# A change to a kernel

A Trainium2 kernel in Tile. Each change is traced through the code before it is run; then its result is given, and at the end why.

## The inputs

From the reference program:

~~~python
D_MODEL = 1024
BATCH = 1
SEQ = 1024
DEPTH = 1
CHUNK = 64
Q_BLOCK = 128
HEAD_DIM = 64
FOX_HEADS = 8
DSA_HEADS = 8
IDX_HEADS = 8
IDX_DIM = 32
TOPK_MAX = 256
ROPE_THETA = 500000.0
ROPE_FRACTION = 4
D_FF = 2816
N_SUBLAYERS = 3
NORM_EPS = 1e-6
FOX_WIDTH = FOX_HEADS * HEAD_DIM
DSA_WIDTH = DSA_HEADS * HEAD_DIM
IN_SIZES = (FOX_WIDTH, FOX_WIDTH, FOX_WIDTH, FOX_HEADS, DSA_WIDTH, HEAD_DIM, HEAD_DIM, IDX_HEADS * IDX_DIM, IDX_DIM, IDX_HEADS, D_MODEL, D_MODEL)
D_IN = sum(IN_SIZES)
kernel_name = 'hybrid_fox_dsa_macaron_block'
_drawn_inputs = setup_inputs
def setup_inputs(seed: int = 0) -> dict:
    key = jax.random.key(seed)
    ks = jax.random.split(key, 24)
    L = DEPTH
    def nrm(k, shape, fan_in, gain=1.0):
        return jax.random.normal(k, shape, jnp.float32) * (gain * fan_in ** -0.5)
    x = jax.random.normal(ks[0], (BATCH, SEQ, D_MODEL), jnp.float32)
    c = jax.random.normal(ks[1], (BATCH, D_MODEL), jnp.float32)
    offsets = jax.random.randint(ks[2], (BATCH, 1), 0, 1024) * CHUNK
    positions = (offsets + jnp.arange(SEQ, dtype=jnp.int32)[None, :]).astype(jnp.int32)
    ada_w = nrm(ks[3], (L, D_MODEL, 3 * N_SUBLAYERS * D_MODEL), D_MODEL, 0.5)
    ada_b = 0.02 * jax.random.normal(ks[4], (L, 3 * N_SUBLAYERS * D_MODEL), jnp.float32)
    norm_g = 1.0 + 0.05 * jax.random.normal(ks[5], (L, N_SUBLAYERS, D_MODEL), jnp.float32)
    ffn1_w1 = nrm(ks[6], (L, D_MODEL, D_FF), D_MODEL)
    ffn1_w3 = nrm(ks[7], (L, D_MODEL, D_FF), D_MODEL)
    ffn1_w2 = nrm(ks[8], (L, D_FF, D_MODEL), D_FF)
    w_in = nrm(ks[9], (L, D_MODEL, D_IN), D_MODEL)
    fox_f_bias = 2.0 + 0.1 * jax.random.normal(ks[10], (L, FOX_HEADS), jnp.float32)
    fox_qk_g = 1.0 + 0.05 * jax.random.normal(ks[11], (L, 2, HEAD_DIM), jnp.float32)
    dsa_qk_g = 1.0 + 0.05 * jax.random.normal(ks[12], (L, 2, HEAD_DIM), jnp.float32)
    w_br_fox = nrm(ks[13], (L, FOX_WIDTH, D_MODEL), FOX_WIDTH)
    w_br_dsa = nrm(ks[14], (L, DSA_WIDTH, D_MODEL), DSA_WIDTH)
    w_out = nrm(ks[15], (L, D_MODEL, D_MODEL), D_MODEL)
    ffn2_w1 = nrm(ks[16], (L, D_MODEL, D_FF), D_MODEL)
    ffn2_w3 = nrm(ks[17], (L, D_MODEL, D_FF), D_MODEL)
    ffn2_w2 = nrm(ks[18], (L, D_FF, D_MODEL), D_FF)
    return {'x': x, 'c': c, 'positions': positions, 'ada_w': ada_w, 'ada_b': ada_b,
            'norm_g': norm_g, 'ffn1_w1': ffn1_w1, 'ffn1_w3': ffn1_w3, 'ffn1_w2': ffn1_w2,
            'w_in': w_in, 'fox_f_bias': fox_f_bias, 'fox_qk_g': fox_qk_g, 'dsa_qk_g': dsa_qk_g,
            'w_br_fox': w_br_fox, 'w_br_dsa': w_br_dsa, 'w_out': w_out,
            'ffn2_w1': ffn2_w1, 'ffn2_w3': ffn2_w3, 'ffn2_w2': ffn2_w2}
def setup_inputs(seed=0):
    import zlib
    import numpy as np
    out = dict(_drawn_inputs(seed))
    spreads = {}
    factors = {'ada_b': 3.705, 'norm_g': 4.454, 'fox_f_bias': 64.0, 'fox_qk_g': 8.0, 'dsa_qk_g': 8.0}
    for name, (base, spread) in spreads.items():
        noise = np.random.default_rng([zlib.crc32(name.encode()), seed]).standard_normal(out[name].shape)
        drawn = base * np.exp(spread * noise) if base else spread * noise
        out[name] = jnp.asarray(drawn.astype(out[name].dtype))
    for name, factor in factors.items():
        out[name] = (out[name] * factor).astype(out[name].dtype)
    return out
~~~

## The kernel

This version passes the check below. Parts that the changes do not touch are left out, as marked.

~~~python
from contextlib import ExitStack
import numpy as np
import concourse.bass as bass
import concourse.tile as tile
from concourse import mybir
F32 = mybir.dt.float32
F32R = mybir.dt.float32r
BF16 = mybir.dt.bfloat16
U32 = mybir.dt.uint32
I32 = mybir.dt.int32
U16 = mybir.dt.uint16
AF = mybir.ActivationFunctionType
# ... lines 13 to 17 left out
T = 1024
FF = 2816
NF = FF // 128
H = 512
EPS = 1e-6
BIG = 1e30
# ... lines 24 to 31 left out
def split(k, hi, lo, src, act=True):
# ... lines 33 to 48 left out
    for _ in range(3):
# ... lines 50 to 52 left out
class SquareSum:
    def __init__(self, k, eng=None):
        self.k, self.acc, self.eng = k, None, eng or k.nc.gpsimd
    def add(self, x):
        nc = self.k.nc
        sq = t512(self.k, name="nsq" if self.acc else "nacc")
        nc.scalar.activation(sq, x, AF.Square)
        if self.acc:
            self.eng.tensor_add(self.acc, self.acc, sq)
        else:
            self.acc = sq
def norm_rms(k, acc, tmp, ptile):
    nc = k.nc
    ps = ptile()
    for b in range(4):
        nc.tensor.matmul(ps[:, b:b + 1], acc[:, b * 128:b * 128 + 128], k.ones_col, start=True, stop=True)
    return norm_root(k, ps[:, 0:4], tmp)
# ... lines 70 to 75 left out
def norm_spread(k, r, ptile):
    rb = ptile()
    for b in range(4):
        k.nc.tensor.matmul(rb[:, b * 128:b * 128 + 128], r[:, b:b + 1].to_broadcast([128, 128]), k.ident,
                           start=True, stop=True)
    return rb
def norm_apply(k, s, hf, x, rb, cs=range(8)):
    nc = k.nc
    if cs[0] == 0:
        k.hh[hf], k.hl[hf] = [], []
    u = {}
    def scaled(c):
        u[c] = t512(k, name="nt")
        nc.vector.tensor_mul(u[c], x[c][hf], rb)
    scaled(cs[0])
    for c in cs:
        if c + 1 in cs:
            scaled(c + 1)
        t = u[c]
        nc.scalar.activation(t, t, AF.Identity, scale=k.A[:, s * 8 + c:s * 8 + c + 1],
                             bias=k.mod[:, 3 * s * 8 + c:3 * s * 8 + c + 1])
        a, b = k.h_tile(hf), k.h_tile(hf)
        split(k, a, b, t)
        k.hh[hf].append(a)
        k.hl[hf].append(b)
class Ring:
    def __init__(self, *pools):
        self.split = [(p, n) for p, n, _ in pools for _ in range(n)]
        self.raws = [(p, n) for p, _, n in pools for _ in range(n)]
        self.i = self.j = 0
    def raw(self):
        p, n = self.raws[self.j % len(self.raws)]
        self.j += 1
        return p.tile([128, D], F32, tag="wr", name="wr", bufs=n)
    def pair(self):
        p, n = self.split[self.i % len(self.split)]
        self.i += 1
        return tuple(p.tile([128, D], F32R, tag=t, name=t, bufs=n) for t in ("wh", "wl"))
def load_w(k, src, n):
    nc = k.nc
    raw = k.w.raw()
    nc.sync.dma_start(raw[:, :n], src)
    hi, lo = k.w.pair()
    nc.scalar.activation(hi[:, :n], raw[:, :n], AF.Copy)
    k.lo_eng.tensor_sub(lo[:, :n], raw[:, :n], hi[:, :n].bitcast(F32))
    return hi, lo
def t512(k, dt=F32, name="t", home="c"):
    p, tag, n = k.homes[home]
    return p.tile([128, H], dt, tag=tag, name=name, bufs=n)
class Halves:
    def __init__(self, k, pool, halves, engines):
        self.k, self.pool, self.halves, self.engines, self.n = k, pool, halves, engines, 0
    def split(self, src):
        nc = self.k.nc
        hi, lo = (self.pool.tile([128, H], F32R, tag=t, name=t, bufs=self.halves) for t in ("wh", "wl"))
        nc.scalar.activation(hi, src, AF.Copy)
        self.engines[self.n % len(self.engines)].tensor_sub(lo, src, hi.bitcast(F32))
        self.n += 1
        return hi, lo
    def raw(self, src, i, home="c", name="wr"):
        t = t512(self.k, name=name, home=home)
        self.k.nc.sync.dma_start(t, src[:, i * H:i * H + H])
        return t
def part4(w, c):
    s = slice(c % 4 * 128, c % 4 * 128 + 128)
    return w[c // 4][0][:, s], w[c // 4][1][:, s]
def proj_t(k, ps, w, hf):
    hi, lo = w
    for c in range(8):
        cs = slice(c * 128, c * 128 + 128)
# ... lines 146 to 152 stand in the diff
        hi, lo = w[c // 2] if len(w) == 4 else w[c]
        j = c % 2 * n if len(w) == 4 else 0
        cs = slice(j, j + n)
        mm3(k, ps, k.hh[hf][c][:, o:o + 128], k.hl[hf][c][:, o:o + 128], hi[:, cs], lo[:, cs], c == 0, c == 7)
# ... lines 157 to 164 left out
def rope_tables(k, pos_i, room, inv_t):
# ... lines 166 to 169 left out
    nc.vector.tensor_copy(pf, pos_i)
# ... lines 171 to 177 left out
    for rnd, step in enumerate((4096.0, 1.0, 1.0)):
# ... lines 179 to 213 left out
NA = 432
# ... lines 215 to 219 left out
    nc.vector.tensor_reduce(v, sq, axis=AX.X, op=ALU.add)
# ... lines 221 to 230 left out
def small_parts(k, p, tmp, ps_t):
# ... lines 232 to 234 left out
    sq = tmp.tile([128, T], F32, tag="ir", name="dksq", bufs=2)[:, 0:512]
# ... lines 236 to 288 left out
    for h0 in (0, 2, 4, 6):
# ... lines 290 to 320 left out
def topk(k, tmp):
# ... lines 322 to 328 left out
    for qb in qbs:
# ... lines 330 to 333 left out
        lo, hi = s16[:, :, 0], s16[:, :, 1]
        hs[qb], ls[qb] = (tmp.tile([128, n], U16, name=f"tk{x}{qb}") for x in "hl")
        a = tmp.tile([128, T], U16, tag="tka", name="tka", bufs=1)[:, :n]
        nc.vector.tensor_scalar(a, hi, 32768.0, 65535.0, op0=ALU.is_ge, op1=ALU.mult)
# ... lines 338 to 391 left out
        nc.vector.tensor_scalar(y, s, t, BIG, op0=ALU.is_lt, op1=ALU.mult)
# ... lines 393 to 398 left out
def group(k, src, n, ptile, wide, done, weight=1.9):
# ... lines 400 to 409 left out
    for i in range(4):
        hi, lo = next(src)
        for tk in range(8):
# ... lines 413 to 415 left out
            for c in range(2):
                hh, hl = (t[hf][2 * i + c][:, o:o + 128] for t in (k.hh, k.hl))
                cs = slice(c * n, c * n + n)
# ... lines 419 to 424 left out
def squares(k, tmp, v, t, tk):
    sq = tmp.tile([128, 512], F32, tag="fsq", name="fsq", bufs=1)
# ... lines 427 to 429 left out
def fox_group(k, p, tmp, src, pr, ptile, wide=False):
# ... lines 431 to 433 left out
    def done(tk, ps):
        nc.scalar.activation(t[:, tk, :], ps[:, :384], AF.Copy)
        if tk % 2:
            later(k, 1, lambda: squares(k, tmp, v, t, tk))
# ... lines 438 to 441 left out
def dq_group(k, p, tmp, src, g, ptile, weight):
# ... lines 443 to 445 left out
    def done(tk, ps):
        nc.scalar.activation(t[:, tk, :], ps[:, :256], AF.Copy)
        if tk % 2:
            later(k, 1, lambda: squares(k, tmp, v, t, tk))
# ... lines 450 to 466 left out
class Ahead:
    def __init__(self, k, parts, n):
        self.k, self.parts, self.q, self.n = k, list(parts), [], n
        self.fill(n)
    def fill(self, n):
# ... lines 472 to 500 left out
def q_stacks(k, src, gain, ps_t):
    nc = k.nc
    out = [k.ap0.tile([128, T], F32R, tag="qs", name="qs", bufs=4) for _ in range(2)]
    for hf in range(2):
# ... lines 505 to 508 left out
        for h in range(2):
            own, oth = slice(h * 64, h * 64 + 64), slice(64 - h * 64, 128 - h * 64)
            hi, lo = out[h][own, sl], out[h][oth, sl]
# ... lines 512 to 545 left out
def att_scores(k, p, hd, j, ps2):
    nc = k.nc
    pr = []
    for qb in (2 * j, 2 * j + 1):
# ... lines 550 to 553 left out
        for i in range(n):
            o = ps[:, i * 512:i * 512 + m]
            last = hd.diag and i == n - 1
# ... lines 557 to 570 left out
def att_values(k, p, hd, j, pr, ps_t, ps_y):
    nc = k.nc
    py = ps_y()
# ... lines 574 to 583 left out
    last = None
    for g in range(j + 1):
        pt = ps_t(F32)
        if g == j:
            hi, lo = k.pz[k.pz_i % len(k.pz)]
            k.pz_i += 1
            pairs, sl = ((1, 1, 1), (2, 0, 0), (3, 0, 1)), slice(128, 512)
        else:
            hi = p.tile([128, H], F32R, tag="pth", name="pth", bufs=3)
            lo = p.tile([128, H], F32R, tag="ptl", name="ptl", bufs=3)
            pairs, sl = ((0, 0, 0), (1, 0, 1), (2, 1, 0), (3, 1, 1)), slice(0, 512)
# ... lines 595 to 602 left out
        last = (g, hi, lo)
# ... lines 604 to 655 left out
        for hi, hd in enumerate(heads):
# ... lines 657 to 664 left out
        for _ in prep:
            pass
    yield from att_values(k, p, *pend, ps_t, ps_y)
class ModHalf:
    def __init__(self, k, i, h, bank):
        self.k, self.i, self.h, self.bank, self.raws, self.n = k, i, h, bank, [], 0
# ... lines 671 to 676 left out
    def add(self, n=1):
        k, nc = self.k, self.k.nc
        for kc in range(self.n, self.n + n):
            c = k.cond[:, kc:kc + 1]
            if kc == 0:
                self.acc = t512(k, name="macc")
                nc.vector.tensor_scalar(self.acc, self.raws[0], c, None, op0=ALU.mult)
            else:
                nc.vector.scalar_tensor_tensor(self.acc, self.raws[kc], c, self.acc, op0=ALU.mult, op1=ALU.add)
        self.n += n
    def columns(self):
        t = self.bank()
        for b in range(4):
            self.k.nc.tensor.matmul(t[:, b:b + 1], self.acc[:, b * 128:b * 128 + 128], self.k.ones_col, start=True, stop=True)
        mod_done(self.k, self.i, t, 4 * self.h, 4)
# ... lines 692 to 704 left out
    def steps(self, d_row):
        k, nc = self.k, self.k.nc
        for n in range(8):
            self.load(n + 2)
            self.add()
            yield
        hi, lo = (t512(k, F32R, "mh") for _ in range(2))
        split(k, hi, lo, self.acc)
        for _ in range(10):
            yield
        t = self.bank()
        for j, m in enumerate((hi, lo)):
            nc.tensor.matmul(t[0:1, :], k.ones_r, m, start=j == 0, stop=j == 1)
        r = t512(k, name="mrow")
        nc.scalar.activation(r[0:1, :], t[0:1, :], AF.Copy)
        yield
        d = d_row[self.i][self.h]
        nc.sync.dma_start(d, r[0:1, :])
        yield
        cols = k.c.tile([128, 4], F32, tag="mcol", name="mcol", bufs=2)
        nc.sync.dma_start(cols, d.rearrange("o (b p) -> p (o b)", p=128))
        yield
        mod_done(k, self.i, cols, 4 * self.h, 4)
def side_by_side(gens):
    gens, on, n = list(gens), [], 0
    while gens or on:
        if gens and n % 8 == 0:
            on.append(gens.pop(0))
        for g in list(on):
            if next(g, on) is on:
                on.remove(g)
        n += 1
        yield
# ... lines 738 to 747 left out
PAIRS = NF // 2
class Operands:
    def __init__(self, k, s, x):
        self.k, self.s, self.x, self.rb = k, s, x, [None, None]
        k.B = {n: [] for n in ("b11", "b21", "b22", "t1", "t2", "t3", "t4")}
# ... lines 753 to 755 left out
    def pair(self, name, src, shift=None, home="c"):
# ... lines 757 to 763 left out
        k.B[name].append((a, b))
    def scale(self, c, hf):
        t, i = self.x[c][hf], self.s * 8 + c
        self.k.nc.vector.scalar_tensor_tensor(t, t, self.k.A[:, i:i + 1], self.rb[hf], op0=ALU.mult, op1=ALU.mult)
    def block(self, c):
        self.scale(c, 0)
        self.pair("b11" if c < 4 else "b21", self.x[c][0], self.shift(c), "h0")
    def first(self):
        for c0 in (0, 4):
            for c in range(4):
                self.block(c0 + c)
            yield
    def second(self):
# ... lines 777 to 779 left out
        nc.vector.tensor_sub(d, k.mod[:, i + 4:i + 8], k.mod[:, i:i + 4])
        t2, t3 = [], []
        def sums(c):
            t3.append(t512(k, name="t3"))
            t2.append(t512(k, name="t2"))
            nc.vector.tensor_sub(t3[c], x[c + 4][1], x[c][1])
            nc.vector.tensor_add(t2[c], x[c][0], t3[c])
            self.pair("t2", t2[c], self.shift(c + 4), "h1")
# ... lines 788 to 797 stand in the diff
            nc.vector.tensor_sub(x[c + 4][0], x[c + 4][0], t2[c])
        yield
        for c in range(4):
            nc.vector.tensor_sub(x[c][1], x[c][1], x[c][0])
# ... lines 802 to 804 left out
            self.pair("t4", x[c + 4][0])
        yield
        for c in range(4):
            self.pair("b22", x[c + 4][1], self.shift(c + 4))
# ... lines 809 to 819 stand in the diff
                (self.a11, self.a12)[h][m] = self.wq.raw(self.w13[self.i, :, m], h, home)
    def load2(self):
        for m in range(2):
            self.a21[m], self.a22[m] = (self.wq.raw(self.w13[self.i + PAIRS, :, m], h) for h in range(2))
    def sum32(self, eng):
        sub = eng.tensor_sub
        for m in range(2):
            sub(self.a21[m], self.a11[m], self.a21[m])
            self.s2[m] = t512(self.k, name="s2")
            sub(self.s2[m], self.a22[m], self.a21[m])
    def sum14(self, eng):
        for m in range(2):
            eng.tensor_add(self.a11[m], self.a11[m], self.s2[m])
# ... lines 833 to 838 stand in the diff
        s = slice(c * 128, c * 128 + 128)
        mm3(self.k, ps, w[0][:, s], w[1][:, s], *self.k.B[b][c], c == 0, c == 3)
    def product(self, src, b):
        if self.opened:
            return self.opened.pop(0)
        w, ps = self.weight(src), self.bank()
        for c in range(4):
            self.block(ps, w, b, c)
        return ps
    def tile(self):
        return t512(self.k, name="z")
    def store(self, n, t):
# ... lines 851 to 856 stand in the diff
            nc.vector.tensor_add(out, ps, t)
            return out
        def result(m, j, t):
            if m == 0:
# ... lines 861 to 867 stand in the diff
        for m in range(2):
            u[m] = tile()
            nc.scalar.activation(u[m], product(self.a11[m], "b11"), AF.Copy)
            yield
        for m in range(2):
            result(m, "b11", plus(tile(), product(self.a12[m], "b21"), u[m]))
            yield
        for m in range(2):
            plus(u[m], product(self.s2[m], "t2"), u[m])
            yield
        for m in range(2):
            v[m] = plus(tile(), product(self.a21[m], "t3"), u[m])
            yield
        for m in range(2):
            ps = product(self.a11[m], "t1")
# ... lines 883 to 885 left out
        for m in range(2):
            result(m, "b21", plus(v[m], product(self.a22[m], "t4"), v[m]))
            yield
        for m in range(2):
            result(m, "b12", plus(u[m], product(self.a12[m], "b22"), u[m]))
            if m == 1:
# ... lines 892 to 894 left out
                nc.vector.tensor_sub(g["b12"], g["b12"], g["b11"])
                store("t1", g["b12"])
                t2 = tile()
                nc.vector.tensor_add(t2, g["b11"], t)
# ... lines 899 to 903 left out
def up_all(k, pairs, head, order, steps, ahead, extra, again=False):
    nc = k.nc
    order = order + [(i, n) for i in range(head) for n in range(4, 14)] + [(i, n) for i in range(head, PAIRS) for n in range(14)]
    def stores(last):
        while k.stores and (last or k.stores[0][0] <= k.up_step):
            _, d, t = k.stores.pop(0)
# ... lines 910 to 933 stand in the diff
class Down:
    ORDER = (("a11", "b11", None), ("a12", "b21", "s3"), ("s2", "t2", "s2"), ("a11", "t3", "s1"), ("a22", "t4", "s4"),
             ("a21", "t1", None), ("a12", "b22", None))
    LEAD = 6
    def __init__(self, k, s, w2, wq, bank, d_g, homes, x_in, done):
        self.k, self.s, self.w2, self.wq, self.bank, self.d_g, self.done = k, s, w2, wq, bank, d_g, done
        self.a = {n: [None] * PAIRS for n in ("a11", "a12", "a21", "a22", "s2")}
# ... lines 941 to 947 stand in the diff
    def loads(self, upto):
        while self.loaded < min(upto, 7 * PAIRS):
            p, q = divmod(self.loaded, PAIRS)
            for n in (("a11",), ("a12", "a21"), ("a22",), (), (), (), ())[p]:
                self.load_a(n, q)
            t = self.g[p, q] = t512(self.k, name="g")
            self.k.nc.sync.dma_start(t, self.d_g[q, OPERANDS.index(self.ORDER[p][1])])
            for n, m in {0: [(q - 5, 0)] if q >= 5 else [], 2: [(q, 1)], 3: [(4 + q, 1), (4 + q, 0)]}.get(p, []):
                if n < (4 if p < 3 else 8):
                    t = self.x[n][m] = t512(self.k, name="xc")
                    self.x_in(t, n, m)
            self.loaded += 1
    def sum(self, n, q):
        a, nc = {m: t[q] for m, t in self.a.items()}, self.k.nc
        if n == "s3":
            nc.vector.tensor_sub(a["a11"], a["a11"], a["a21"])
        elif n == "s2":
            t = self.a["s2"][q] = t512(self.k, name="s2")
            nc.vector.tensor_sub(t, a["a22"], a["a11"])
        elif n == "s1":
            nc.vector.tensor_add(a["a21"], a["a21"], a["a22"])
        elif n == "s4":
            nc.vector.tensor_sub(a["a12"], a["a12"], a["s2"])
    def add(self, i, j, d, ps):
# ... lines 972 to 979 stand in the diff
            add(0, 0, d, u[d])
        elif p == 1:
            add(0, 0, d, ps)
            done(self.x[d][0], d, 0)
# ... lines 984 to 990 left out
        elif p == 4:
            add(1, 0, d, ps)
            done(self.x[4 + d][0], 4 + d, 0)
        elif p == 5:
            add(0, 1, d, ps)
            add(1, 1, d, ps)
            done(self.x[4 + d][1], 4 + d, 1)
        else:
            add(0, 1, d, ps)
            done(self.x[d][1], d, 1)
    def run(self, steps={}):
        k = self.k
        for p, (first, _, early) in enumerate(self.ORDER):
            ps = [self.bank() for _ in range(4)]
            ops = []
            def mms(d, q):
                w, m = ops[q]
                c = slice(d * 128, d * 128 + 128)
                mm3(k, ps[d], w[0][:, c], w[1][:, c], *m, q == 0, q == PAIRS - 1)
            together = PAIRS - 3 if p == 6 else PAIRS
# ... lines 1011 to 1016 stand in the diff
                w = self.wq.split(self.a[first][q])
                ops.append((w, self.wq.split(self.g.pop((p, q)))))
                if early not in (None, "s2"):
                    self.sum(early, q)
                if q < together:
                    for d in range(4):
                        mms(d, q)
            for d in range(4):
# ... lines 1025 to 1030 stand in the diff
    for br in range(2):
        for pr in range(4):
            a = p.tile([128, T], F32R, tag="yw", name="yh", bufs=16)
            b = p.tile([128, T], F32R, tag="yw", name="yl", bufs=16)
            for hf in range(2):
                sl = slice(hf * H, hf * H + H)
# ... lines 1037 to 1039 left out
            y.append((a, b))
    m = [[None] * 8, [None] * 8]
    for d0 in range(0, 8, 2):
        raws = [[k.wq.raw(wbr[d0 + i], j, "g") for j in range(2)] for i in range(2)]
        w = [[k.wq.split(t) for t in r] for r in raws]
        ps = {}
        for br in range(2):
            for i in range(2):
                for hf in range(2):
                    ps[br, i, hf] = q = pt1()
                    for kb in range(4):
                        sl = slice(hf * H, hf * H + H)
# ... lines 1052 to 1088 left out
    at = [0] * len(gens)
# ... lines 1090 to 1094 left out
    for g, _ in gens:
        for _ in g:
            pass
def beside(gen, n, main, total):
    done, sum_ = 0, 0.0
# ... lines 1100 to 1104 left out
    for _ in gen:
# ... lines 1106 to 1111 left out
    for _ in gen:
# ... lines 1113 to 1115 left out
        with tc.high_priority(offset=1500):
# ... lines 1117 to 1121 left out
def chain(*gens):
    for g in gens:
        yield from g
def layer(tc, xT, c, pos, ada_w, ada_b, ng, inv, w13a, w2a, w_a, w_f, w_q, w_g, fb, fg, dg, wbr, wout, w13b, w2b, out):
    with ExitStack() as es:
        k = K()
        k.nc = nc = tc.nc
        def pool(stack, name, **kw):
            if kw.get("space") != DRAM:
                kw["reuse_waits"] = "tile"
            return stack.enter_context(tc.tile_pool(name=name, bufs=1, **kw))
# ... lines 1133 to 1150 left out
        k.ident = cst([128, 128], F32, "ident")
        k.ident_r = cst([128, 128], F32R, "ident_r")
        k.ident_b = cst([128, 128], BF16, "ident_b")
        k.causal_b = cst([128, 128], BF16, "causal_b")
        k.mod = cst([128, 72], F32, "mod")
# ... lines 1156 to 1162 left out
        d_x = dram([8, 128, T], "d_x")
        d_row = [[dram([1, H], f"d_row{i}{h}") for h in range(2)] for i in range(9)]
        k.d_na = dram([8, 128, NA], "d_na")
        k.d_dkv = dram([128, 8, 128], "d_dkv")
        k.d_f = dram([8, T], "d_f")
        k.d_qkv = [dram([128, 8, 384], f"d_qkv{i}") for i in range(4)]
        k.d_dq = [dram([128, 8, 128], f"d_dq{i}") for i in range(4)]
        k.d_gate = dram([16, 128, T], "d_gate")
        k.d_y = [[dram([128, T], f"d_y{b}{i}") for i in range(4)] for b in range(2)]
# ... lines 1172 to 1180 stand in the diff
            bank = lambda: pp.tile([128, H], F32, tag="b", name="b", bufs=8)
            x = [[t512(k, name="x") for _ in range(2)] for _ in range(8)]
            rms = [None, None]
# ... lines 1184 to 1190 stand in the diff
            def opened(c):
# ... lines 1192 to 1197 stand in the diff
                k.ada_b = const_in([128, 72], "ada_b", ada_b)
                k.ng = const_in([128, 24], "ng", ng)
                on = t512(k, name="on")[:, 0:128]
                nc.gpsimd.memset(on, 1.0)
                nc.gpsimd.affine_select(k.ident, on, pattern=[[-1, 128]], compare_op=ALU.is_equal, fill=0.0, base=0,
                                        channel_multiplier=1)
                for n in range(8):
                    mod[1, 0].load(n + 1)
                    mod[0, 0].load(n + 1)
                for i in range(4):
                    pairs[i].load1("c", (0,))
                sq = SquareSum(k, nc.vector)
                for i in range(8):
                    sq.add(x[i][0])
                wq.engines = [nc.gpsimd]
                ps = bank()
                for b in range(4):
                    nc.tensor.matmul(ps[:, b:b + 1], sq.acc[:, b * 128:b * 128 + 128], k.ones_col, start=True, stop=True)
                mod[1, 0].add(2)
                rms[0] = norm_root(k, ps[:, 0:4], rp)
                mod[1, 0].add(6)
                ops.rb[0] = norm_spread(k, rms[0], bank)
# ... lines 1220 to 1226 stand in the diff
                    p.opened = [bank() for _ in range(2)]
# ... lines 1228 to 1263 stand in the diff
                g2 = const_in([128, 2], "g2", fg)
# ... lines 1265 to 1334 stand in the diff
                nc.sync.dma_start(k.d_na[tk], t[:, :NA])
            def first(tk):
                ps = bank()
                proj_n(k, ps[:, :NA], wa, NA, tk)
# ... lines 1339 to 1342 left out
            stats(1)
            first(3)
            rb = norm_spread(k, rms[1], bank)
            ps = [bank() for _ in range(4)]
            for c in range(8):
                norm_apply(k, 1, 1, down.x, rb, [c])
                for b in range(4):
                    o = slice(b * 128, b * 128 + 128)
                    mm3(k, ps[b][:, :NA], k.hh[1][c][:, o], k.hl[1][c][:, o], *wa[c], c == 0, c == 7)
# ... lines 1352 to 1358 stand in the diff
        k.mask = {qb: sp.tile([128, (qb + 1) * 128], BF16, name=f"mk{qb}") for qb in range(2)}
        for qb in range(2):
            nc.gpsimd.memset(k.mask[qb], 0.0)
            nc.gpsimd.memset(k.mask[qb][0:64, qb * 128 + 64:qb * 128 + 128], BIG)
        k.thr = sp.tile([128, 6], F32, name="thr")
        with ExitStack() as ph:
            fp = pool(ph, "fox")
            ip = pool(ph, "idx")
            pp = pool(ph, "ps2", space=PSUM)
            pj = lambda: pp.tile([128, H], F32, tag="pj", name="pj", bufs=2)
            pt = lambda dt: pp.tile([128, H], dt, tag="pt", name="pt", bufs=2)
            p2 = lambda: pp.tile([128, T], F32, tag="p2", name="p2", bufs=2)
            k.na = ip.tile([128, 8, NA], F32, name="na")
# ... lines 1372 to 1374 left out
            g0 = chain(fox_group(k, fp, fp, w_f[0], 0, pj), fox_group(k, fp, fp, w_f[1], 1, pj))
            weave((index_scores(k, ip, ip, pt, p2), 9), (g0, 18))
            while k.tails:
                tick(k)
        k.ap0 = pool(s3, "att0")
        with ExitStack() as ph:
            fp = pool(ph, "fox2")
            tp = pool(ph, "topk")
            pq = pool(ph, "ps2b", space=PSUM)
            pj = lambda: pq.tile([128, H], F32, tag="pj", name="pj", bufs=8)
# ... lines 1385 to 1400 left out
            py = lambda: pp.tile([128, H], F32, tag="py", name="py", bufs=2)
# ... lines 1402 to 1420 left out
        bank = lambda: pp.tile([128, H], F32, tag="b", name="b", bufs=8)
        with ExitStack() as ph:
# ... lines 1423 to 1427 left out
            rp = pool(ph, "rms", side="right")
# ... lines 1429 to 1433 left out
            sq, rms = [SquareSum(k), SquareSum(k)], [None, None]
            ops = Operands(k, 2, x)
            pairs = [UpPair(k, i, w13b, wq, bank, d_g[1]) for i in range(PAIRS)]
            def load_x(j):
# ... lines 1438 to 1442 left out
            def squares(hf):
                for i in range(8):
                    sq[hf].add(x[i][hf])
            def stats(hf):
                rms[hf] = norm_rms(k, sq[hf].acc, rp, bank)
            def spread(hf):
                ops.rb[hf] = norm_spread(k, rms[hf], bank)
            def of_dve():
                wq.engines = [nc.vector]
            halves = [ops.first(), ops.second()]
            more = lambda hf: next(halves[hf], None)
            rest = side_by_side(ModHalf(k, 7, h, bank).steps(d_row) for h in range(2))
            steps = {
                0: [lambda: load_x(0)], 3: [lambda: load_x(1)], 8: [lambda: squares(0)], 9: [lambda: stats(0)],
                10: [lambda: keep(0), lambda: spread(0)],
                11: [lambda: more(0), pairs[0].load1], 12: [lambda: more(0), pairs[0].load2],
                13: [pairs[1].load1, lambda: pairs[0].sum32(nc.gpsimd)], 14: [pairs[2].load1, of_dve]}
            for n in range(9):
                steps.setdefault(n, []).append(lambda: [next(rest, None) for _ in range(4)])
            mixer_out(k, m, x, wout, bank, steps)
# ... lines 1463 to 1477 stand in the diff
def _nat(w):
    n = w.shape[1]
    return np.ascontiguousarray(w.reshape(4, 2, 128, n).transpose(0, 2, 1, 3).reshape(4, 128, 2 * n))
def _cols(w):
    n = w.shape[0] // 128
    return np.ascontiguousarray(w.reshape(n, 128, -1, 128).transpose(2, 1, 0, 3).reshape(-1, 128, n * 128))
def layout(x, c, positions, ada_w, ada_b, norm_g, ffn1_w1, ffn1_w3, ffn1_w2, w_in, fox_f_bias, fox_qk_g, dsa_qk_g,
# ... lines 1485 to 1489 left out
    return {
# ... lines 1491 to 1497 left out
        "w13a": _up(ffn1_w1[0], ffn1_w3[0]),
        "w2a": con(ffn1_w2[0].reshape(NF, 128, D)),
        "w_a": _nat(np.concatenate([iq, ik, dk, dv, iw, ff], 1)),
# ... lines 1501 to 1511 left out
def kernel(**inputs):
# ... lines 1513 to 1516 left out
    for name, a in layout(**{n: np.asarray(v) for n, v in inputs.items()}).items():
        arrays[f"in_{name}"] = a
        args.append(nc.dram_tensor(f"in_{name}", a.shape, mybir.dt.from_np(a.dtype), kind="ExternalInput").ap())
    args.append(nc.dram_tensor("out_dram", (8, 128, T), F32, kind="ExternalOutput").ap())
# ... lines 1521 to 1525 left out
~~~

## The check

Each version is built for the chip and then run in the instruction-level simulator with its race detector on. The run must end, and the outputs must be finite and agree with the reference within bounds. A version can fail by a data race, a semaphore race, a deadlock, NaN or inf, wrong values, a read of memory that it has not written, or a refusal by the build. The simulator fills memory that was never written with NaN and refuses most reads of bytes that still belong to an earlier tile. Tile gives a tile its slot at its first write; tiles of one tag take their slots in the order in which the code first writes them, while other ready work may be reordered; a deadlock over slots is found when the kernel is built.

## Change 1, to the kernel above

~~~diff
--- before.py
+++ after.py
@@ -146,7 +146,8 @@
         mm3(k, ps, hi[:, cs], lo[:, cs], k.hh[hf][c], k.hl[hf][c], c == 0, c == 7)
         yield
 def load_group(k, src, n):
-    return [load_w(k, src[i], 2 * n) for i in range(4)]
+    w, k.early = k.early, []
+    return w + [load_w(k, src[i], 2 * n) for i in range(len(w), 4)]
 def proj_n(k, ps, w, n, tk):
     hf, o = tk // 4, (tk % 4) * 128
     for c in range(8):
@@ -788,10 +789,8 @@
         for c in range(4):
             self.scale(c, 1)
             self.scale(c + 4, 1)
-            if c:
-                sums(c - 1)
-        sums(3)
-        yield
+            sums(c)
+            yield
         for c in range(4):
             self.pair("t3", t3[c], d[:, c:c + 1], "h1")
         for c in range(4):
@@ -809,11 +808,11 @@
         yield
 OPERANDS = ("b11", "b21", "b22", "t1", "t2", "t3", "t4")
 class UpPair:
-    def __init__(self, k, i, w13, wq, bank, d_g):
-        self.k, self.i, self.w13, self.wq, self.bank, self.d_g = k, i, w13, wq, bank, d_g
+    def __init__(self, k, i, w13, wq, bank, d_g, early=False):
+        self.k, self.i, self.w13, self.wq, self.bank, self.d_g, self.early = k, i, w13, wq, bank, d_g, early
         self.a11, self.a21, self.a12, self.a22, self.s2 = ([None, None] for _ in range(5))
         self.run = self.steps()
-        self.ahead, self.opened = [], []
+        self.ahead, self.opened, self.taken = [], [], 0
     def load1(self, home="g", halves=(0, 1)):
         for m in range(2):
             for h in halves:
@@ -833,6 +832,11 @@
             eng.tensor_sub(self.a12[m], self.a12[m], self.s2[m])
     def split_ahead(self, *srcs):
         self.ahead += [self.wq.split(t) for t in srcs]
+    def split_more(self, upto):
+        srcs = [t for w in (self.s2, self.a21, self.a11, self.a22, self.a12) for t in w]
+        while len(self.ahead) < upto and self.taken < 10:
+            self.split_ahead(srcs[self.taken])
+            self.taken += 1
     def weight(self, src):
         return self.ahead.pop(0) if self.ahead else self.wq.split(src)
     def block(self, ps, w, b, c):
@@ -851,6 +855,7 @@
         k = self.k
         k.stores.append((k.up_step + 4, self.d_g[self.i, OPERANDS.index(n)], t))
     def steps(self):
+        early = self.early
         nc, tile, product, store = self.k.nc, self.tile, self.product, self.store
         u, v, z, g = [None, None], [None, None], {}, {}
         def plus(out, ps, t):
@@ -861,7 +866,7 @@
                 z[j] = t
                 nc.scalar.activation(t, t, AF.Silu)
             else:
-                nc.vector.tensor_mul(t, t, z[j])
+                (nc.gpsimd if early and j == "b11" else nc.vector).tensor_mul(t, t, z[j])
                 g[j] = t
                 if j != "b12":
                     store(j, t)
@@ -910,24 +915,30 @@
             nc.sync.dma_start(d, t)
     for i, n in order:
         p = pairs[i]
-        if n == (8 if i < 2 else 4):
-            p.sum14(nc.vector if i < 2 else nc.gpsimd)
-        if n == 5 and i < PAIRS - 1 and (again or i >= head - 1):
+        by_hand = again and i == 0
+        if n == (8 if i < 2 and not by_hand else 4):
+            p.sum14(nc.vector if i < 2 and not by_hand else nc.gpsimd)
+        l1, l2, l3 = (8, 10, 12) if by_hand else (5, 9, 9)
+        if n == l1 and i < PAIRS - 1 and (again or i >= head - 1):
             pairs[i + 1].load1()
-        if n == 9 and i < PAIRS - 1:
+        if n == l2 and i < PAIRS - 1:
             pairs[i + 1].load2()
+        if n == l3 and i < PAIRS - 1:
             pairs[i + 1].sum32(nc.gpsimd)
         if (i, n) == (1, 4):
             p.wq.engines = [nc.vector, nc.gpsimd]
         if (i, n) == (PAIRS - 1, 8):
             ahead()
+        if by_hand:
+            p.split_more(3)
         next(p.run)
         k.up_step += 1
         stores(False)
         for f in steps.get(k.up_step, ()):
             f()
-        if i >= 2 and len(order) - k.up_step < (PAIRS - 2) * 14:
+        if i >= 2 and len(order) - k.up_step < (PAIRS - 2) * 14 and k.up_step % 8:
             next(extra, None)
+        yield
     for _ in extra:
         pass
     stores(True)
@@ -941,7 +952,7 @@
         self.g, self.u, self.loaded = {}, {}, 0
         self.homes = list(homes)
         self.x = [[None] * 2 for _ in range(8)]
-        self.x_in = x_in
+        self.x_in, self.late, self.step = x_in, [], 0
     def load_a(self, n, q):
         i, half = (q, n[0] == "a" and n[1] == "2") if n[2] == "1" else (q + PAIRS, n[1] == "2")
         self.a[n][q] = self.wq.raw(self.w2[i], int(half), self.homes.pop(0), "a")
@@ -972,8 +983,13 @@
         k, db = self.k, 4 * i + d
         t = self.x[db][j]
         k.nc.vector.scalar_tensor_tensor(t, ps, k.G[:, self.s * 8 + db:self.s * 8 + db + 1], t, op0=ALU.mult, op1=ALU.add)
+    def stores(self, last=False):
+        while self.late and (last or self.late[0][0] <= self.step):
+            self.late.pop(0)[1]()
     def out(self, p, d, ps):
-        u, add, done, nc = self.u, self.add, self.done, self.k.nc
+        u, add, nc = self.u, self.add, self.k.nc
+        def done(*a):
+            self.late.append((self.step + 5, self.done(*a)))
         if p == 0:
             u[d] = t512(self.k, name="u")
             nc.scalar.activation(u[d], ps, AF.Copy)
@@ -1011,6 +1027,8 @@
             for q in range(PAIRS):
                 for f in steps.get((p, q), ()):
                     f()
+                self.step += 1
+                self.stores()
                 self.loads(p * PAIRS + q + 1 + self.LEAD)
                 if early == "s2":
                     self.sum("s2", q)
@@ -1025,6 +1043,8 @@
                 for q in range(together, PAIRS):
                     mms(d, q)
                 self.out(p, d, ps[d])
+                if p == 6 and self.s == 2:
+                    self.stores(True)
 def branches(k, p, wbr, pt1):
     nc = k.nc
     y = []
@@ -1172,9 +1192,10 @@
         s1, s2 = ExitStack(), ExitStack()
         hp[0] = pool(s1, "h0", side="right")
         d_g = [dram([PAIRS, 7, 128, H], f"d_g{i}") for i in range(2)]
+        w0s = ExitStack()
         with ExitStack() as ph:
-            k.wq = wq = Halves(k, pool(ph, "w0", side="right"), 8, [nc.vector, nc.gpsimd])
-            rp = pool(ph, "rms0", side="right")
+            k.wq = wq = Halves(k, pool(w0s, "w0", side="right"), 8, [nc.vector, nc.gpsimd])
+            rp = k.c
             k.homes = {"h0": (hp[0], "h", 16), "h1": (hp[1], "h", 16), "c": (pool(ph, "common0"), "t", 52)}
             k.homes["g"] = k.homes["c"]
             pp = pool(ph, "ps1", space=PSUM)
@@ -1184,7 +1205,7 @@
             def load_x(t, i, j):
                 nc.sync.dma_start(t, xT[i, :, j * H:j * H + H])
             head = 5
-            pairs = [UpPair(k, i, w13a, wq, bank, d_g[0]) for i in range(PAIRS)]
+            pairs = [UpPair(k, i, w13a, wq, bank, d_g[0], i < head) for i in range(PAIRS)]
             ops = Operands(k, 0, x)
             mod = {(i, h): ModHalf(k, i, h, bank) for h in range(2) for i in range(2)}
             k.up_step, k.stores = 0, []
@@ -1192,6 +1213,43 @@
                 for p in pairs[:2]:
                     for m in range(2):
                         p.block(p.opened[m], p.first_w[m], "b11", c)
+            def consts():
+                yield
+                nc.vector.tensor_copy(k.ident_r, k.ident)
+                nc.vector.tensor_copy(k.ident_b, k.ident)
+                cm = t512(k, name="cm")[:, 0:128]
+                nc.gpsimd.memset(cm, 0.0)
+                nc.gpsimd.affine_select(cm, cm, pattern=[[-1, 128]], compare_op=ALU.is_ge, fill=BIG, base=0,
+                                        channel_multiplier=1)
+                nc.vector.tensor_copy(k.causal_b, cm)
+                yield
+                nc.vector.tensor_scalar(k.g_dq, k.g_dq, -0.125, None, op0=ALU.mult)
+                k.g_fk = g2[:, 1:2]
+                nc.vector.tensor_scalar(g2[:, 0:1], g2[:, 0:1], -0.125, None, op0=ALU.mult)
+                k.g_fq = g2[:, 0:1]
+                yield
+                rope_tables(k, pos_i, t512(k, name="rt"), it)
+                yield
+            sq1 = [SquareSum(k), SquareSum(k)]
+            wa = []
+            def done(t, i, j):
+                sq1[j].add(t)
+                return lambda: nc.sync.dma_start(d_x[i, :, j * H:j * H + H], t)
+            def stats(j):
+                rms[j] = norm_rms(k, sq1[j].acc, rp, bank)
+            def h0(cs):
+                if cs[0] == 0:
+                    rms[0] = norm_spread(k, rms[0], bank)
+                norm_apply(k, 1, 0, down.x, rms[0], cs)
+            def load_wa(c):
+                t = t512(k, name="war")[:, 0:NA]
+                nc.sync.dma_start(t, w_a[c // 2][:, c % 2 * NA:c % 2 * NA + NA])
+                hi, lo = (t512(k, F32R, "wa")[:, 0:NA] for _ in range(2))
+                nc.scalar.activation(hi, t, AF.Copy)
+                nc.gpsimd.tensor_sub(lo, t, hi.bitcast(F32))
+                wa.append((hi, lo))
+            down = Down(k, 0, w2a, wq, bank, d_g[0], ["h0"] * 11 + ["h1"] * 16 + ["c"] * 6 + ["h0"] * 5 + ["c"] * 6, load_x, done)
+            rest = side_by_side(ModHalf(k, i, h, bank).steps(d_row) for i in range(2, 7) for h in range(2))
             with tc.manual_schedule():
                 for i in range(8):
                     load_x(x[i][0], i, 0)
@@ -1220,7 +1278,7 @@
                 row = mod[0, 0].row()
                 mod[1, 0].columns()
                 mod[0, 0].columns_of_row(row)
-                for i in range(2):
+                for i in range(3):
                     pairs[i].split_ahead(*pairs[i].a11)
                 for p in pairs[:2]:
                     p.first_w = [p.weight(None) for _ in range(2)]
@@ -1228,36 +1286,57 @@
                 for c in range(4):
                     ops.block(c)
                     opened(c)
-                for i in range(2, 4):
-                    pairs[i].split_ahead(*pairs[i].a11)
+                pairs[3].split_ahead(*pairs[3].a11)
                 run = lambda i: [next(pairs[i].run) for _ in range(2)]
                 step = lambda i: next(pairs[i].run)
-                run(0)
-                run(1)
                 for n in range(8):
                     mod[1, 1].load(n + 1)
                     mod[0, 1].load(n + 1)
                     mod[1, 1].add()
                     mod[0, 1].add()
-                    if n == 5:
-                        pairs[4].load1("c", (0,))
-                for i in range(2):
-                    pairs[i].load1("c", (1,))
+                pairs[4].load1("c", (0,))
                 for i in range(8):
                     load_x(x[i][1], i, 1)
-                for i in range(2, 5):
+                for i in range(head):
                     pairs[i].load1("c", (1,))
+                pairs[0].load1()
+                pairs[0].load2()
+                run(0)
+                run(1)
+                pairs[4].split_ahead(*pairs[4].a11)
                 run(2)
-                run(3)
-                pairs[4].split_ahead(*pairs[4].a11)
-                for i in range(2):
-                    pairs[i].split_ahead(*pairs[i].a12)
+                pairs[0].split_ahead(*pairs[0].a12)
+                sq = SquareSum(k)
+                for i in range(8):
+                    sq.add(x[i][1])
+                    if i == 3:
+                        step(3)
+                        mod[1, 1].columns()
+                        mod[0, 1].columns()
+                        for c in range(4, 6):
+                            ops.block(c)
+                        step(3)
+                        for c in range(6, 8):
+                            ops.block(c)
+                pairs[1].split_ahead(*pairs[1].a12)
                 step(4)
-                mod[1, 1].columns()
-                mod[0, 1].columns()
+                rms[1] = norm_rms(k, sq.acc, rp, bank)
                 step(4)
-                for c in range(4, 8):
-                    ops.block(c)
+                step(0)
+                ops.rb[1] = norm_spread(k, rms[1], bank)
+                second = ops.second()
+                more = lambda: next(second, None)
+                pairs[2].split_ahead(*pairs[2].a12)
+                step(0)
+                pairs[0].sum32(nc.gpsimd)
+                for i in range(1, head):
+                    more()
+                    step(i)
+                    if i + 2 < head:
+                        pairs[i + 2].split_ahead(*pairs[i + 2].a12)
+                    step(i)
+                up = up_all(k, pairs, head, [], {1: [more], 2: [more], 4: [more], 6: [more]}, lambda: down.loads(down.LEAD),
+                            chain(consts(), rest), True)
                 k.fbias = const_in([128, 8], "fbias", fb[None, :].to_broadcast([128, 8]))
                 k.g_dk = const_in([128, 64], "g_dk", dg[1:2, :].to_broadcast([128, 64]))
                 k.g_dq = const_in([128, 64], "g_dq", dg[0:1, :].to_broadcast([128, 64]))
@@ -1265,70 +1344,20 @@
                 it = const_in([128, 12], "inv", inv)
                 pos_i = k.c.tile([128, 8], I32, name="pos_i")
                 nc.sync.dma_start(pos_i, pos)
-                pairs[0].load1()
-                pairs[0].load2()
-                sq = SquareSum(k)
-                for i in range(8):
-                    sq.add(x[i][1])
-                    if i % 2 and i < 7:
-                        pairs[2 + i // 2].split_ahead(*pairs[2 + i // 2].a12)
-                run(0)
-                step(1)
-                rms[1] = norm_rms(k, sq.acc, rp, bank)
-                step(1)
-                step(2)
-                ops.rb[1] = norm_spread(k, rms[1], bank)
-                step(2)
-                second = ops.second()
-                next(second)
-                run(3)
-                pairs[0].sum32(nc.vector)
-                run(4)
-                wq.engines = [nc.vector, nc.gpsimd]
-            def consts():
-                yield
-                nc.vector.tensor_copy(k.ident_r, k.ident)
-                nc.vector.tensor_copy(k.ident_b, k.ident)
-                cm = t512(k, name="cm")[:, 0:128]
-                nc.gpsimd.memset(cm, 0.0)
-                nc.gpsimd.affine_select(cm, cm, pattern=[[-1, 128]], compare_op=ALU.is_ge, fill=BIG, base=0,
-                                        channel_multiplier=1)
-                nc.vector.tensor_copy(k.causal_b, cm)
-                yield
-                nc.vector.tensor_scalar(k.g_dq, k.g_dq, -0.125, None, op0=ALU.mult)
-                k.g_fk = g2[:, 1:2]
-                nc.vector.tensor_scalar(g2[:, 0:1], g2[:, 0:1], -0.125, None, op0=ALU.mult)
-                k.g_fq = g2[:, 0:1]
-                yield
-                rope_tables(k, pos_i, t512(k, name="rt"), it)
-                yield
-            sq = [SquareSum(k), SquareSum(k)]
-            wa = []
-            def done(t, i, j):
-                nc.sync.dma_start(d_x[i, :, j * H:j * H + H], t)
-                sq[j].add(t)
-            def stats(j):
-                rms[j] = norm_rms(k, sq[j].acc, rp, bank)
-            def h0(cs):
-                if cs[0] == 0:
-                    rms[0] = norm_spread(k, rms[0], bank)
-                norm_apply(k, 1, 0, down.x, rms[0], cs)
-            def load_wa(c):
-                t = t512(k, name="war")[:, 0:NA]
-                nc.sync.dma_start(t, w_a[c // 2][:, c % 2 * NA:c % 2 * NA + NA])
-                hi, lo = (t512(k, F32R, "wa")[:, 0:NA] for _ in range(2))
-                nc.scalar.activation(hi, t, AF.Copy)
-                nc.gpsimd.tensor_sub(lo, t, hi.bitcast(F32))
-                wa.append((hi, lo))
-            down = Down(k, 0, w2a, wq, bank, d_g[0], ["h0"] * 11 + ["h1"] * 16 + ["c"] * 6 + ["h0"] * 5 + ["c"] * 6, load_x, done)
-            rest = side_by_side(ModHalf(k, i, h, bank).steps(d_row) for i in range(2, 7) for h in range(2))
-            more = lambda: next(second, None)
-            up_all(k, pairs, head, [], {1: [more], 2: [more], 4: [more], 6: [more]},
-                   lambda: down.loads(down.LEAD), chain(consts(), rest), True)
+                for _ in range(10):
+                    next(up)
+            wq.engines = [nc.vector, nc.gpsimd]
+            for _ in up:
+                pass
             wq.engines = [nc.vector]
             steps = {(5, 4): [lambda: stats(0)], (5, 6): [lambda: h0(range(4))], (5, 8): [lambda: h0(range(4, 8))]}
             steps.update({(5, c): steps.get((5, c), []) + [lambda c=c: load_wa(c - 1)] for c in range(1, 9)})
             down.run(steps)
+            w0s.close()
+            w1 = pool(s1, "w1", side="right")
+            k.w = Ring((w1, 3, 1))
+            k.early = [load_w(k, w_f[0][i], 768) for i in range(3)]
+            down.stores(True)
             def natural(tk, ps):
                 t = t512(k, name="nat")
                 nc.scalar.activation(t[:, :NA], ps[:, :NA], AF.Copy)
@@ -1352,7 +1381,8 @@
             for b in range(4):
                 natural(4 + b, ps[b])
         w2 = pool(s2, "w2")
-        k.w = Ring((pool(s1, "w1", side="right"), 3, 1), (w2, 2, 2))
+        k.w = Ring((w1, 3, 1), (w2, 2, 2))
+        k.w.i, k.w.j = len(k.early), 1
         s3 = ExitStack()
         sp = pool(s3, "s")
         k.s = {qb: sp.tile([128, (qb + 1) * 128], F32, name=f"s{qb}") for qb in range(2, 8)}
@@ -1463,15 +1493,18 @@
             keep(1)
             squares(1)
             next1 = lambda: more(1)
+            first1 = lambda: [more(1) for _ in range(4)]
             down = Down(k, 2, w2b, wq, bank, d_g[1], ["h0"] * 16 + ["h1"] * 16 + ["g"] * 12, lambda t, i, j: nc.sync.dma_start(t, d_x2[i, j]),
-                        lambda t, i, j: nc.sync.dma_start(out[i, :, j * H:j * H + H], t))
+                        lambda t, i, j: lambda: nc.sync.dma_start(out[i, :, j * H:j * H + H], t))
             last = side_by_side(ModHalf(k, 8, h, bank).steps(d_row) for h in range(2))
             k.up_step, k.stores = 0, []
-            up_all(k, pairs, 3, [(i, n) for i in range(3) for n in range(4)],
-                   {1: [lambda: stats(1)], 3: [lambda: spread(1)], 4: [next1], 12: [next1], 14: [next1], 16: [next1],
-                    18: [next1]}, lambda: down.loads(down.LEAD), chain(iter([None] * 20), last))
+            for _ in up_all(k, pairs, 3, [(i, n) for i in range(3) for n in range(4)],
+                   {1: [lambda: stats(1)], 3: [lambda: spread(1)], 4: [first1], 12: [next1], 14: [next1], 16: [next1],
+                    18: [next1]}, lambda: down.loads(down.LEAD), chain(iter([None] * 20), last)):
+                pass
             wq.engines = [nc.vector]
             down.run()
+            down.stores(True)
 def _up(w1, w3):
     w = np.stack([w1, w3]).reshape(2, 8, 128, NF, 128)
     return np.ascontiguousarray(w.transpose(3, 2, 0, 1, 4).reshape(NF, 128, 2, D))
~~~

### Trace

1. Hunks, in order.
   - `load_group` takes `k.early` first.
   - `Operands.second` yields after each `sums(c)`.
   - `UpPair` gains `early`, `taken` and `split_more`. For early pairs the `b11` product runs on `nc.gpsimd`.
   - `up_all` becomes a generator with `by_hand` for pair 0, and skips `extra` on every eighth step.
   - `Down` delays its output DMAs through `late`.
   - Pool `w0` moves to `w0s`, and `rp` becomes `k.c`.
   - Helper definitions move up, and the head is reordered under `manual_schedule`.
   - `w1` opens early and three `load_w` calls fill it. `k.w.i` and `k.w.j` are set afterwards.
   - The second block gets `first1`, lambda-valued `done` and a loop over `up_all`.

2. Does every head pair still enter `up_all` after four trips of `run`? Pairs 0, 1 and 2 get two each from `run(0..2)`. Pair 3 gets two `step(3)` inside the square loop, and pair 4 two `step(4)`. Then `step(0)` comes twice and the loop gives pairs 1 to 4 two each. All hold four, which matches n = 4.

3. Weight slots: `Halves` has 8. The a11 splits of pairs 0, 1, 2 and 3 take 1 to 8. Pair 4's a11 takes 1, 2, whose readers (`opened(c)`) are already emitted. Pair 0's a12 takes 3, 4 (pair 1's a11, also read by `opened`). Pair 1's a12 takes 5, 6 after `run(2)`. Pair 2's a12 takes 7, 8 after both `step(3)`. Pair 3's a12 takes 1, 2 after both `step(4)`. Pair 4's a12 takes 3, 4 after both `step(0)`. Each reuse follows its readers in code order.

4. Is b21 complete before `step(0)`? `ops.block(c)` runs for c = 4, 5 and then 6, 7 at i == 3 of the square loop. `mod[1, 1].columns()` and `mod[0, 1].columns()` come just before, so the upper halves of A and the shift exist. `rb[0]` stays in its bank until block 7, while the four opened banks are drained by `run(0)` and `run(1)`. That leaves at least three of the eight banks.

5. `pairs[0].load1()` now precedes the split of `pairs[0].a12`. It replaces the tiles with fresh ones of the same content. The earlier a12 tile becomes write-only, and the a11 split was made before. `sum14` then alters the new tiles only after the a12 split for b21. The values hold.

6. Tag "t", 52 slots, under fixed order. Just after the reload: x 16, a11 of pair 4 is 2, a12 of pairs 1 to 4 is 8, pair 0 holds 8, and two mod accumulators make 36. After the u tiles and splits, at the last head trip: x 16, pair 0's 8, s2 2, u 10, g 5, t2 and t3 8, one z, so 50. Any temporary inside `pair` is in left-out lines. The old order reached `second`'s next chunk with the same set, and then loaded pair 1 at n = 5; this one waits until n = 8 and 10. The new peak is not higher there.

7. Does `second` supply operands in time? It now has four yields for c = 0..3, consumed by `more()` at i = 1..4. Up-steps 1, 2, 4 and 6 then take the t3 chunk, the t1 chunk, the t4 chunk and b22, as earlier. `sums(c)` follows `scale(c, 1)` and `scale(c + 4, 1)`, which it reads. All eight `sq.add(x[i][1])` precede the in-place scaling. The second block uses `first1` for four and then the same calls.

8. Does `split_more` order agree with the products? Its list is s2, a21, a11, a22, a12, two each. The products at n = 4..13 use s2, a21, a11, a22, a12. `sum14` runs at n == 4, before `split_more(3)`, so a11 and a12 are split after their sums. Three splits at most are pending, and pair 0 takes ten in ten trips. Pair 1's `sum32` at n == 12 follows `load2` at 10 and precedes its own n = 4.

9. The ten `next(up)` calls run exactly pair 0, n 4..13. `consts` starts only for i >= 2, so `it`, `pos_i`, `g2` and `k.g_dq` are bound and loaded first. `extra` gets about 100 calls and its remainder is drained at the end.

10. Operand legality: `nc.gpsimd.tensor_mul(t, t, z[j])` takes SBUF tiles, since `plus` wrote `t` from PSUM on VectorE. The Trainium skill's PSUM page bars GpSimd from PSUM, and that bar does not reach this call.

11. Late stores: `self.done(*a)` squares now and returns the DMA. After `done`, the x tile is read but never written. p = 4 appends at step 55, due at 60, which is p 5, q 4. p = 6 appends at 77, due at 82, and is reached by `down.stores(True)`. In block two the flush follows each `out`. Both `done` arguments return a callable, and all sixteen tiles reach DRAM.

12. Does `w1` collide with `w0`? `w0` is 8 x 2 x 2 KiB = 32 KiB; `w1` is 3 x 8 + 4 = 28 KiB, opened after `w0s.close()` on the right above `h0`. Nothing after `down.run` in the block uses `wq`. Tile orders the first writes behind the old tiles. Then i = 3 and j = 1 send the fourth weight to `w2`, so no held `w1` slot is asked for again. 768 equals 2 x 384.

13. `load_w` reads `k.lo_eng`, and the first `load_group` caller must be `w_f[0]`. Where both are set lies in left-out lines. `fox_group(..., w_f[0], ...)` is the first printed group.

14. `rp = k.c`: each root is spread before the next root is made, in the head and in `stats(0)`/`stats(1)` alike. The growth is a few small tiles.

15. Weighing: no step reached a fault. The riskiest new accesses are the early `w1` fills over `w0`'s bytes, closed by `w0s.close()` after `down.run(steps)` together with `k.w.i, k.w.j = len(k.early), 1`. What remains open is the near-full "t" tag and the unprinted `k.lo_eng`. The forecast is a pass.

Verdict before the run: it passes the check (chance of passing: 81 in 100).

### Result

The version passed the check. It also gave the right result on a Trainium2 chip.

## Why change 1 passed

A near version deadlocked:

~~~text
DeadlockException: Deadlock detected!
Tile wr_7531 (needed by I-7532, InstDMACopy from kernel.py::117) is waiting for a slot of tag 'wr' (without tag= or offset=, a tile's tag is its name) of pool 'w1' (bufs=1); all of that tag's slots are held by wr_7101.
Tile wh_7103 (needed by I-7105, InstActivation from kernel.py::119) is waiting for a slot of tag 'wh' (without tag= or offset=, a tile's tag is its name) of pool 'w1' (bufs=3); all of that tag's slots are held by wh_6583, wh_6589, wh_6595.
[cut]
~~~

From that version to this one:

~~~diff
--- before.py
+++ after.py
@@ -1383,4 +1383,5 @@
         w2 = pool(s2, "w2")
         k.w = Ring((w1, 3, 1), (w2, 2, 2))
+        k.w.i, k.w.j = len(k.early), 1
         s3 = ExitStack()
         sp = pool(s3, "s")
~~~

The easiest place to break is the handover of three early weights. `k.early = [load_w(k, w_f[0][i], 768) for i in range(3)]` fills all three `wh`/`wl` slots of `w1`. They stay held until the first fox group's matmuls read them, and that group also needs a fourth weight.

`k.w = Ring((w1, 3, 1), (w2, 2, 2))` then makes a ring with both counters at 0. Its pair list is w1, w1, w1, w2, w2 and its raw list is w1, w2, w2. `k.w.i, k.w.j = len(k.early), 1` sets them to 3 and 1, so the fourth weight takes its pair and its raw tile from `w2`.

The near version lacks only that line. Its next load takes raw and pair from `w1`. The message shows this: wh_7103 waits on bufs=3 slots held by wh_6583, wh_6589 and wh_6595, likely the early three. Its source, likely wr_7101, cannot be released before I-7105 reads it, so wr_7531 waits on the single `wr` slot. The deciding rule comes from the message and the check's text: a tile waits until a slot of its pool and tag is free.

The trace in hindsight. The forecast was right. Step 12 decided it, naming the counter line and the fourth weight. Step 11 is false in "the flush follows each `out`": the condition is `if p == 6 and self.s == 2`, so only the last product's outs flush that way; earlier ones go out by `self.stores()` five steps later. Step 6's "not higher there" rested on left-out lines inside `pair`, and step 13's `k.lo_eng` and first `load_group` caller are not printed either. The pass settles for this kernel that tag "t" does not deadlock and that `k.lo_eng` is set in time.

To carry over. When weights are loaded early and a new rotation object is then built over the same pool, check that its counters start past the slots still held, for every tag it hands out.
